# A change to a kernel

A Trainium2 kernel in raw Bass. Each change is traced through the code before it is run; then its result is given, and at the end why.

## The inputs

From the reference program:

~~~python
D_MODEL = 1024
BATCH = 1
SEQ = 256
DEPTH = 1
MLA_HEADS = 8
MLA_Q_RANK = 384
MLA_KV_RANK = 256
MLA_NOPE = 64
MLA_ROPE = 32
MLA_V = 64
ROPE_BASE = 10000.0
DIFF_HEADS = 4
DIFF_D = 64
IN_SPLITS = (MLA_Q_RANK, MLA_KV_RANK, MLA_ROPE,
             2 * DIFF_HEADS * DIFF_D, 2 * DIFF_HEADS * DIFF_D, DIFF_HEADS * 2 * DIFF_D)
IN_WIDTH = sum(IN_SPLITS)
IN_OFFSETS = tuple(int(v) for v in np.cumsum(IN_SPLITS)[:-1])
REL_BUCKETS = 32
REL_MAX_DIST = 128
MEM_LEN = 256
MEM_HEADS = 4
MEM_HEAD_DIM = D_MODEL // MEM_HEADS
D_FF = 2816
Q_BLOCK = 128
ALPHA = (2.0 * DEPTH) ** 0.25
BETA = (8.0 * DEPTH) ** -0.25
LN_EPS = 1e-5
RMS_EPS = 1e-6
DEPTH_2 = 2
HEAD_DIM = 64
N_HEADS = D_MODEL // HEAD_DIM
HEADS_A = (N_HEADS * 3) // 8
HEADS_B = N_HEADS // 4
HEADS_C = N_HEADS - HEADS_A - HEADS_B
D_A = HEADS_A * HEAD_DIM
D_B = HEADS_B * HEAD_DIM
D_C = HEADS_C * HEAD_DIM
D_MIX = D_A + D_B + D_C
D_PROJ = 2 * D_A + 2 * D_B + 3 * D_C
CONV_A_WIDTH = 31
CONV_C_WIDTH = 3
def setup_inputs(seed=0):
    out = dict(first_inputs(seed))
    for name, value in second_inputs(seed + 1).items():
        if name != "x":
            out[name + "_2"] = value
    for name, value in third_inputs(seed + 2).items():
        if name != "x":
            out[name + "_3"] = value
    return out
def setup_inputs(seed=0):
    import zlib
    import numpy as np
    out = dict(_drawn_inputs(seed))
    spreads = {}
    factors = {'q_norm_g': 8.0,
     'kv_norm_g': 8.0,
     'lam_q1': 3.017,
     'lam_k1': 4.56,
     'lam_q2': 2.973,
     'lam_k2': 4.108,
     'diff_norm_g': 3.338,
     'b_gate': 4.084,
     'norm1_g_3': 8.0,
     'q_norm_g_3': 8.0,
     'k_norm_g_3': 8.0,
     'conv_b_3': 8.0,
     'd_skip_3': 200.0,
     'ssd_norm_g_3': 8.0,
     'norm2_g_3': 8.0,
     'w_peer_q_3': 3.755,
     'peer_keys1_3': 3.769,
     'peer_keys2_3': 3.819,
     'peer_u_3': 4.098,
     'peer_v_3': 3.735}
    for name, (base, spread) in spreads.items():
        noise = np.random.default_rng([zlib.crc32(name.encode()), seed]).standard_normal(out[name].shape)
        drawn = base * np.exp(spread * noise) if base else spread * noise
        out[name] = __import__('jax').numpy.asarray(drawn.astype(out[name].dtype))
    for name, factor in factors.items():
        out[name] = (out[name] * factor).astype(out[name].dtype)
    return out
~~~

## The kernel

This version passes the check below. Parts that the changes do not touch are left out, as marked.

~~~python
import math
from contextlib import ExitStack
import numpy as np
import concourse.bass as bass
from concourse import mybir
from concourse.alu_op_type import AluOpType as ALU
F32 = mybir.dt.float32
F32R = mybir.dt.float32r
U32 = mybir.dt.uint32
ACT = mybir.ActivationFunctionType
AX = mybir.AxisListType
P = 128
D = 1024
SEQ = 256
NT = SEQ // P
# ... lines 16 to 18 left out
RING = 4
# ... lines 20 to 37 left out
NKEY = 128
class Stage:
    def __init__(self, kind, slot, tile, cols, ends, split, widths=(), nk=0):
        self.kind, self.slot, self.tile, self.cols, self.split = kind, slot, tile, cols, split
# ... lines 42 to 46 left out
def plan():
    stages = {}
    slot = tile = 0
# ... lines 50 to 52 left out
        slot, tile = slot + len(cols), tile + len(ends)
    def tok(name, nk, widths, split=True):
# ... lines 55 to 61 left out
    def rows(name, nk, split=False):
        add(name, "rows", [SLOT] * nk, [nk, nk], split)
    def feat(name, ntile, split=True):
# ... lines 65 to 101 left out
    cols, order, run_end, count = [], [], [], [0, 0]
# ... lines 103 to 114 left out
STAGES, NSLOT, COLS, ORDER, RUN_END = plan()
# ... lines 116 to 123 left out
K_ID, K_UT, K_IOTA = 0, 128, 256
# ... lines 125 to 139 left out
NA, NB = 24, 12
N0 = NA + NB
def peer_up(f):
    return f if f <= N0 else N0 + 1 + 3 * (f - N0 - 1) if f <= 2 * N0 else 4 * N0 + 1 + 2 * (f - 2 * N0 - 1)
def peer_down(f):
    if f < N0:
        return N0 + 1 + 3 * f + 2
    if f < 2 * N0:
        return N0 + 1 + 3 * (f - N0) + 1
    return 2 * NKEY - 1 if f == NKEY - 1 else 4 * N0 + 1 + 2 * (f - 2 * N0) + 1
# ... lines 150 to 153 left out
        slot, c0 = s.slot, 0
# ... lines 155 to 223 left out
        at = 0
# ... lines 225 to 291 left out
def build(nc, wstream, rows, mixrow, cols, diag, consts, relb, keys, x_tok, xT_in, memT_in, ws, out, tbuf):
    ctx = ExitStack()
    with ctx:
# ... lines 295 to 297 left out
        def S(name):
            if name not in sems:
                sems[name] = ctx.enter_context(nc.semaphore(name))
            return sems[name]
        ring = sb("ring", [P, RING, SLOT])
        res = sb("res", [P, NT, D])
# ... lines 304 to 312 left out
        psum = ctx.enter_context(nc.psum_tensor("psum", [P, 8, HALF], F32))
        ident, ut, iota = kc[:, K_ID:K_ID + P], kc[:, K_UT:K_UT + P], kc[:, K_IOTA:K_IOTA + P]
# ... lines 315 to 336 left out
        def wait_lin(eng, g):
            if g > 0:
                for t in range(NT):
                    eng.wait_ge(S(f"lin_out{t}"), g)
# ... lines 341 to 352 left out
        class Splitter:
# ... lines 354 to 356 left out
            def one(self, o, turn=0):
                eng, s = self.eng, self.slots[o]
                w = COLS[s]
                raw, hi = ring[:, s % RING, 0:w], wpair[:, 0, o % PAIRS, 0:w]
                if self.high:
                    eng.wait_ge(S(f"loaded{s % RING}"), 16 * (s // RING + 1) + 16 * (LOOP // RING) * turn)
                    if o >= PAIRS:
                        eng.wait_ge(S("w_used"), o - PAIRS + 1 + LOOP * turn)
                    eng.copy(hi, raw).then_inc(S("w_hi"), 1)
                else:
                    eng.wait_ge(S("w_hi"), o + 1 + LOOP * turn)
                    eng.tensor_tensor(wpair[:, 1, o % PAIRS, 0:w], raw, hi.bitcast(F32), ALU.subtract)\
                       .then_inc(S("w_lo"), 1)
# ... lines 370 to 401 left out
        class Chain:
            def __init__(self, eng, name):
                self.eng, self.sem, self.n = eng, S(name), 0
            def mark(self, ins):
                ins.then_inc(self.sem, 1)
                self.n += 1
            def wait(self, but=0):
                if self.n > but:
                    self.eng.wait_ge(self.sem, self.n - but)
            def __call__(self, ins):
                self.mark(ins)
                self.wait()
# ... lines 414 to 477 left out
        def pe_feat(pe, name, src, after=None, middle=None, between=lambda i: None, where=None):
# ... lines 479 to 499 left out
        def pe_transpose(pe, name, srcs, ready=None, first=0):
            for i, group in enumerate(srcs, first):
# ... lines 502 to 506 left out
                for j, src in enumerate(group):
                    r = src.shape[-1]
                    mm = pe.transpose(psum[0:r, 6 + q % 2, j * P:(j + 1) * P], src, ident)
# ... lines 510 to 576 left out
        def pe_ffn(pe, name):
# ... lines 578 to 592 left out
            def down(f, i=0):
# ... lines 594 to 598 left out
                for nn in range(2):
                    for t in range(NT):
                        products(pe, bank(s.tile + nn, t), [hpair[:, a, (f0 + f) % 2, tt(t)] for a in (0, 1)],
                                 part(w, slice(nn * HALF, (nn + 1) * HALF)), f == 0, False,
                                 "down_done" if nn + t == 2 else None)
                hold(slot)
            body, head = LOOP // 3, 2
            turns = (n - head - 1) // body
# ... lines 607 to 610 left out
            with pe.Fori(0, turns) as i:
                for f in range(head, head + body):
                    up(f + 1, i)
                    down(f, i)
            for f in range(head + turns * body, n - 1):
                up(f + 1)
# ... lines 617 to 625 stand in the diff
                products(pe, bank(s.tile + nn, t), [hpair[:, a, (h + j) % 2, tt(t)] for a in (0, 1)],
                         part(ws_[j], slice(nn * HALF, (nn + 1) * HALF)), False, j == 1,
                         f"lin_done{t}" if j == 1 else None)
            for slot in slots:
                hold(slot)
        H0 = FT0["peer"]
        D0 = H0 - 2 * (H0 // NF)
        def pe_peer_up(pe, f, i=0, step=0, ks=range(KD)):
            s = STAGES["peer"]
            slot = s.slot + peer_up(f)
            if ks[0] == 0:
                pe.wait_ge(S("hid_act"), H0 + f - 1 + step * i)
# ... lines 638 to 646 left out
        def pe_peer_down(pe, h, f, i=0, step=0):
            s = STAGES["peer"]
            slot = s.slot + peer_down(f)
            w = weights(pe, slot, i)
            pe.wait_ge(S("hid_out"), H0 + h + 1 + step * i)
            for nn in range(2):
                for t in range(NT):
                    products(pe, bank(s.tile + nn, t), [hpair[:, a, h % 2, tt(t)] for a in (0, 1)],
                             part(w, slice(nn * HALF, (nn + 1) * HALF)), h == 0, False,
                             "down_done" if nn + t == 2 else None)
            hold(slot)
        def pe_peer(pe):
            def round3(k, i=0):
                pe_peer_up(pe, N0 + 1 + k, i, 4)
                pe_peer_down(pe, 2 * k, N0 + k, i, 8)
                pe_peer_down(pe, 2 * k + 1, k, i, 8)
            def round2(f, i=0):
                pe_peer_up(pe, f + 1, i, 6)
                pe_peer_down(pe, f, f, i, 6)
            pe_peer_up(pe, N0)
            for k in range(4):
                round3(k)
            with pe.Fori(0, N0 // 4 - 2) as i:
                for k in range(4, 8):
                    round3(k, i)
            for k in range(N0 - 4, N0):
                round3(k)
            with pe.Fori(0, (NKEY - 2 - 2 * N0) // 6) as i:
                for f in range(2 * N0, 2 * N0 + 6):
# ... lines 676 to 682 stand in the diff
            return small[:, 512 + (f % 2) * SEQ:512 + (f % 2 + 1) * SEQ]
        def loop_tiles(eng, split, name, step):
            n, per = NF, 3
            o = ORDER[STAGES[name].slot][1]
            body, head = LOOP // per, 2
            turns = (n - head - 1) // body
            def turn(f, i=0):
                step(f, i)
                if f < n - 1:
                    for k in range(per * (f + 1), per * (f + 2)):
                        split.one(o + k, i)
# ... lines 694 to 696 left out
            with eng.Fori(0, turns) as i:
                for f in range(head, head + body):
                    turn(f, i)
            for f in range(head + turns * body, n):
# ... lines 701 to 731 left out
        def act_peer(act, split):
            o = ORDER[STAGES["peer"].slot][1]
            def gelu(f, read, i=0, step=0):
                act.wait_ge(S("hid_done"), H0 + f + 1 + step * i)
                if read is not None:
                    act.wait_ge(S("hid_out"), read)
                act.activation(gated(f), psum[:, 4 + f % 2, 0:SEQ], ACT.Gelu).then_inc(S("hid_act"), 1)
            def consumed(f):
                return H0 + 2 * (f - 2 - N0) + 1 if f < 2 * N0 + 2 else H0 + f - 1
            def round3(k, i=0, slots=3):
                f = N0 + 1 + k
                gelu(f, consumed(f) + 8 * i if k > 0 else None, i, 4)
                for j in range(slots):
                    split.one(o + N0 + 4 + 3 * k + j, i)
            def round2(f, i=0, slots=2):
                gelu(f + 1, consumed(f + 1) + 6 * i, i, 6)
                for j in range(slots):
                    split.one(o + 4 * N0 + 1 + 2 * (f + 1 - 2 * N0) + j, i)
            gelu(N0, None)
            split.to(o + N0 + 4)
            for k in range(4):
                round3(k)
            with act.Fori(0, N0 // 4 - 2) as i:
                for k in range(4, 8):
                    round3(k, i)
            for k in range(N0 - 4, N0):
                round3(k, 0, 3 if k < N0 - 1 else 2)
            round2(2 * N0)
            turns = (NKEY - 3 - 2 * N0) // 6
# ... lines 761 to 768 stand in the diff
                return H0 + k + 1 + (max(0, k - NA) if k < N0 else NB)
            def weight(f):
                return wexp[:, :, bass.ds(f - NA, 1)].rearrange("p s o -> p (s o)")
            def fresh_tile(k, h, i, wi, hi, step):
                f = N0 + k
                dve.wait_ge(S("hid_act"), H0 + f + 1 + step * i)
# ... lines 775 to 778 left out
                dve_halves(dve, h, whole(h), H0 + h + 1 + hi * i)
            def early_tile(k, i, wi):
# ... lines 781 to 790 left out
                dve_halves(dve, h, src, H0 + h + 1 + 8 * i)
            def round3(k, i=0):
                wi = 4 if k + 1 < NA else 8
                for j in range(2):
                    split.one(o + N0 + 4 + 3 * k + j, i)
                fresh_tile(k + 1, 2 * k + 2, i, wi, 8, 4)
                early_tile(k + 1, i, wi)
                split.one(o + N0 + 6 + 3 * k, i)
            def round2(f, i=0, slots=2):
                fresh_tile(f - N0, f, i, 6, 6, 6)
                for j in range(slots):
                    split.one(o + 4 * N0 + 1 + 2 * (f + 1 - 2 * N0) + j, i)
            split.to(o + N0 + 4)
# ... lines 804 to 813 left out
            for k in range(N0 - 5, N0 - 1):
                round3(k)
            for j in range(2):
                split.one(o + N0 + 4 + 3 * (N0 - 1) + j)
            turns = (NKEY - 2 - 2 * N0) // 6
            with dve.Fori(0, turns) as i:
                for f in range(2 * N0, 2 * N0 + 6):
                    round2(f, i)
            for f in range(2 * N0 + 6 * turns, NKEY):
                round2(f, 0, 2 if f < NKEY - 2 else NKEY - 1 - f)
# ... lines 824 to 837 left out
        def halves(h):
            return slice(h * HALF, (h + 1) * HALF)
        class Rows:
            def __init__(self, dve, chain, stage, scale):
                self.dve, self.chain, self.s, self.scale = dve, chain, STAGES[stage], scale
            def add(self, t, h):
                r = res[:, t, halves(h)]
                self.dve.wait_ge(S(f"lin_done{t}"), self.s.tile + h + 1)
                self.dve.scalar_tensor_tensor(out=r, in0=bank(self.s.tile + h, t), scalar=self.scale, in1=r, op0=ALU.mult,
                                              op1=ALU.add).then_inc(S(f"lin_out{t}"), 1)
            def added(self, t, h=1):
                self.dve.wait_ge(S(f"lin_out{t}"), self.s.tile + h + 1)
            def stats(self, t, h):
                self.added(t, h)
                self.chain.mark(self.dve.bn_stats(bst[:, t, 6 * h:6 * h + 6], res[:, t, halves(h)]))
            def spread(self, t, eps):
                self.chain.wait()
# ... lines 855 to 859 left out
            def rms(self, name, t, h, dst):
                self.dve.scalar_tensor_tensor(out=dst[:, t, halves(h)], in0=res[:, t, halves(h)],
                                              scalar=rstd[:, t:t + 1], in1=row_of(name)[:, halves(h)], op0=ALU.mult,
                                              op1=ALU.mult).then_inc(S("normed"), 1)
            def layer(self, name, t, h):
                r, row = res[:, t, halves(h)], row_of(name)
                self.chain(self.dve.scalar_tensor_tensor(out=r, in0=r, scalar=mv[:, t, 0:1], in1=row[:, halves(h)],
                                                         op0=ALU.subtract, op1=ALU.mult))
                self.dve.scalar_tensor_tensor(out=r, in0=r, scalar=rstd[:, t:t + 1], in1=row[:, D:][:, halves(h)],
# ... lines 869 to 871 left out
            def row_used(self, name):
                self.normed(name, 1)
                self.dve.nop().then_inc(S("row_used"), 1)
        def dve_rms(dve, rows, name, joint):
# ... lines 876 to 880 left out
            rows.added(0)
# ... lines 882 to 885 left out
        def dve_rms_last(dve, rows, name):
            rows.added(1)
# ... lines 888 to 915 left out
        def act_sqrt(act, name):
            i = NORMS.index(name)
            act.activation(spare, eps_col, ACT.Sqrt)
            for t in range(NT):
                one = slice(t, t + 1)
                if name in LAYER:
                    act.wait_ge(S("norm_ms"), 2 * LAYER.index(name) + t + 1)
                    act.activation(sd[:, one], ms[:, one], ACT.Sqrt).then_inc(S("norm_sd"), 1)
                    continue
                for h in range(2):
                    if name in BEFORE:
                        act.wait_ge(S("normed"), 4 * NORMS.index(BEFORE[name]) + 2 * t + h + 1)
                    else:
                        act.wait_ge(S(f"lin_out{t}"), STAGES[SOURCE[name]].tile + h + 1)
                    act.activation(hn[:, t, halves(h)], res[:, t, halves(h)], ACT.Square,
                                   accum_out=ssq[:, t, h:h + 1]).then_inc(S("norm_sq"), 1)
                    act.wait_ge(S("norm_sq"), 4 * RMS.index(name) + 2 * t + h + 1)
                    if h == 0:
                        act.activation(part_ms[:, one], ssq[:, t, 0:1], ACT.Identity, bias=eps_col,
# ... lines 935 to 953 left out
        def conv(eng, chain, pad, acc, tiles, upto, taps, w0, b0=None):
            for k in range(upto):
                for f in tiles:
# ... lines 957 to 962 left out
                    else:
                        chain.wait(len(tiles) - 1)
# ... lines 965 to 981 left out
        def pe_attn(pe, a, piece=lambda i: None):
            n, u = a.units, a.u0
            for i in range(n + 2):
# ... lines 985 to 1001 left out
                if 0 <= j < n:
# ... lines 1003 to 1005 left out
                    for e in range(2):
                        for k in range(a.nk(j)):
                            mm = pe.transpose(psum[:, 6 + j % 2, e * SEQ + k * P:e * SEQ + (k + 1) * P],
                                              pbuf(j)[:, e, k * P:(k + 1) * P], ident)
# ... lines 1010 to 1047 left out
        def dve_attn(dve, chain, a, put, amid=lambda i: None, behind=lambda i: None):
# ... lines 1049 to 1120 left out
        xs = region(0, NT, 2048)
        y3 = region(4096, NT, 2048)
        bT = region(8192, 8, SEQ)
        cT = region(10240, 8, SEQ)
# ... lines 1125 to 1132 stand in the diff
        def zz(t, n, last=19968):
            k = 2 * n + t
            return region(25600 + 512 * k, 512) if k < 6 else region(last + 512 * (k - 6), 512)
        def y_pair(i, a):
# ... lines 1137 to 1143 left out
        sc3 = region(4096, NT, 16, NKEY)
        sc3b = region(8192, NT, 16, NKEY)
# ... lines 1146 to 1164 left out
        wexp = region(0, SEQ, NKEY - NA)
        ga = region(SEQ * (NKEY - NA), NA, SEQ)
# ... lines 1167 to 1183 left out
        def bias_mla(dve, chain, i, sc, to):
            m = mask[:, i % 2, 0:sc.shape[-1]].unsqueeze(1).to_broadcast([P, 2, sc.shape[-1]])
# ... lines 1186 to 1192 left out
        def bias_moba(dve, chain, i, sc, to):
# ... lines 1194 to 1197 left out
            chain.wait()
# ... lines 1199 to 1209 left out
        def _(sp):
            for s in range(RING):
                if s == 3:
                    sp.wait_ge(S("x_in3"), 16)
                sp.dma_start(ring[:, s, :], wstream[s]).then_inc(S(f"loaded{s}"), 16)
            def load(s, i=0):
                split, o = ORDER[s - RING]
                sp.wait_ge(S("w_lo" if split else "raw_used"), o + 1 + RING * i)
                sp.dma_start(ring[:, s % RING, :], wstream[s + RING * i]).then_inc(S(f"loaded{s % RING}"), 16)
            s = RING
            while s < NSLOT:
# ... lines 1221 to 1223 left out
                turns = (end - s) // RING
                if turns > 1:
                    with sp.Fori(0, turns) as i:
                        for p in range(RING):
                            load(s + p, i)
                    s += turns * RING
# ... lines 1230 to 1238 stand in the diff
            split = Splitter(pool)
            pool.memset(relx, NEG).then_inc(S("relx"), 1)
            pool.wait_ge(S("w_lo"), 8)
            pool.dma_start(kc[:, :], consts[:, 0:384]).then_inc(S("c_base"), 16)
            pool.dma_start(res[:, :, :], x_tok.rearrange("b (t p) d -> p (b t) d", p=P)).then_inc(S("x_res"), 16)
# ... lines 1244 to 1249 left out
            pool.dma_start(mixp, mixrow.to_broadcast([P, 1024])).then_inc(S("c_mixp"), 16)
            def load_row(name):
# ... lines 1252 to 1254 left out
                pool.dma_start(par[:, m % 2, :], rows[m:m + 1, :].to_broadcast([P, 2048])).then_inc(S(f"row{m % 2}"), 16)
# ... lines 1256 to 1280 left out
            pool.dma_start(distm, consts[:, K_DIST:K_DIST + 512].rearrange("p (t k) -> p t k", t=2)).then_inc(S("c_dist"), 16)
            load_row("ssdn")
            pool.wait_ge(S("moba_done"), 1)
            pool.dma_start(uto, consts[:, K_UTO:K_UTO + 3 * P]).then_inc(S("c_uto"), 16)
# ... lines 1285 to 1291 stand in the diff
                    pool.wait_ge(S("skip3"), NT * m + t + 1)
                    xm = xs[:, t, m * HALF:(m + 1) * HALF].rearrange("p (h d) -> p h d", d=64)
                    dt = tiny[:, 9, 32 * t + 8 * m:32 * t + 8 * m + 8]
                    pool.tensor_tensor(xm, xm, dt.unsqueeze(2).to_broadcast([P, 8, 64]), ALU.mult)\
# ... lines 1296 to 1298 left out
            split.at = ORDER[STAGES["peer"].slot][1]
            pool.wait_ge(S("w_lo"), split.at)
            split.to(split.at + NA + 2)
            wait_tr(pool, Q["peer"] + 2)
# ... lines 1303 to 1309 left out
        def _(pe):
# ... lines 1311 to 1322 left out
            def ln1_between(i):
                if i == 1:
                    pe.wait_ge(S("trow"), 1)
                if i == 2:
                    pe_norm(pe, "ln1", res)
# ... lines 1328 to 1376 left out
            pe_tok(pe, "memv1", of(memT), between=lambda i: pe_norm(pe, "ln2", res) if i == 2 else None)
# ... lines 1378 to 1385 left out
            pe_norm(pe, "ln3", res)
            x_comes("ln3")
            pe_ffn(pe, "ffn1")
            for l in range(2):
# ... lines 1390 to 1443 left out
                for t in range(NT):
                    for f in range(3):
                        mm = pe.matmul(psum[:, 4 + t, f * P:(f + 1) * P], cacc[:, f, tt(t)], ident, start=False,
# ... lines 1447 to 1473 left out
            def xs_groups(n):
                if 2 <= n <= 5:
                    m = n - 2
                    pe.wait_ge(S("silu3"), m + 1)
                    for i in range(2):
# ... lines 1479 to 1481 left out
                        for j in range(4):
                            mm = pe.transpose(psum[:, 6 + q % 2, j * P:(j + 1) * P],
                                              cvb[:, m % 2, 2 * i + j % 2, tt(j // 2)], ident)
# ... lines 1485 to 1498 left out
            pe.wait_ge(S("segs"), 1)
            pe.wait_ge(S("ssd_consts"), 1)
# ... lines 1501 to 1513 left out
            for i in range(SSD_H + 2):
                if i in (2, 3):
                    gate_piece(i - 2)
                if i < SSD_H:
# ... lines 1518 to 1521 left out
                        pe.matmul(psum[:, 6 + g % 2, 0:256], bT[:, g, 0:P], cT[:, g, :], start=True, stop=True)
                        pe.matmul(psum[:, 6 + g % 2, 256:384], bT[:, g, P:2 * P], cT[:, g, P:2 * P], start=True,
                                  stop=True).then_inc(S("cb_done"), 1)
# ... lines 1525 to 1531 stand in the diff
                h = i - 2
                if h >= 0:
                    g, m = h // 4, ebuf[:, h % 4, :]
# ... lines 1535 to 1548 left out
            def y_group(i):
# ... lines 1550 to 1554 left out
                for j in range(4):
                    c = 2 * i + j // 2
                    mm = pe.transpose(psum[:, 6 + q % 2, j * P:(j + 1) * P], y3[:, j % 2, c * P:(c + 1) * P], ident)
# ... lines 1558 to 1564 left out
            for k in range(16):
# ... lines 1566 to 1571 left out
                for nn in range(2):
                    for t in range(NT):
                        products(pe, bank(s.tile + nn, t), [xpair[:, a, k % 8, tt(t)] for a in (0, 1)],
                                 part(w, halves(nn)), k == 0, False)
# ... lines 1576 to 1579 left out
            for nn in range(2):
                for t in range(NT):
                    for j in range(2):
                        products(pe, bank(s.tile + nn, t), [xpair[:, a, 6 + j, tt(t)] for a in (0, 1)],
                                 part(w[j], halves(nn)), False, j == 1, f"lin_done{t}" if j == 1 else None)
# ... lines 1585 to 1612 left out
            pe_transpose(pe, "peer", [[sel[:, a, t, :] for a in (0, 1) for t in range(NT)],
                                      [sel[:, 2, t, :] for t in range(NT)]])
            wait_lin(pe, STAGES["peer"].tile)
# ... lines 1616 to 1632 left out
        def _(act):
# ... lines 1634 to 1636 left out
            def lin(name, t, put, ns=None):
                s = STAGES[name]
                for n in range(s.ntile) if ns is None else ns:
                    split.cover(name, n)
                    act.wait_ge(S(f"lin_done{t}"), s.tile + n + 1)
                    put(n, bank(s.tile + n, t)).then_inc(S(f"lin_out{t}"), 1)
# ... lines 1643 to 1722 left out
            for l in range(2):
# ... lines 1724 to 1740 left out
                for t in range(NT):
                    act.wait_ge(S(f"lin_done{t}"), s.tile + 1)
                    act.activation(buv[:, t, :], bank(s.tile, t), ACT.Gelu_apprx_tanh).then_inc(S(f"lin_out{t}"), 1)
# ... lines 1744 to 1761 left out
            for n in range(s.ntile):
# ... lines 1763 to 1766 left out
                if n < 4:
                    for t in range(NT):
                        act.wait_ge(S(f"lin_out{t}"), s.tile + n + 1)
                        act.activation(sq3[:, t, c], qkv[:, t, c], ACT.Square).then_inc(S("qk_sq"), 1)
            def gates(name, ns=(0, 1)):
                s = STAGES[name]
                for n in ns:
                    split.cover(name, n)
                    for t in range(NT):
# ... lines 1776 to 1778 left out
                        act.activation(g3[:, t, n * HALF:(n + 1) * HALF], bank(s.tile + n, t),
                                       ACT.Sigmoid).then_inc(S(f"lin_out{t}"), 1)
# ... lines 1781 to 1841 left out
            for t in range(NT):
# ... lines 1843 to 1845 left out
                copy(g3[:, t, 0:HALF], bank(s.tile, t)).then_inc(S(f"lin_out{t}"), 1)
# ... lines 1847 to 1850 left out
            act.wait_ge(S("segs"), 1)
# ... lines 1852 to 1874 left out
            for t in range(NT):
                act.wait_ge(S(f"lin_done{t}"), s.tile + 2)
                act.activation(g3[:, t, HALF:D], bank(s.tile, t), ACT.Sigmoid).then_inc(S(f"lin_out{t}"), 1)
# ... lines 1878 to 1902 left out
            o = ORDER[STAGES["peer"].slot][1]
            def early(f):
                act.wait_ge(S("hid_done"), H0 + f + 1)
# ... lines 1906 to 1915 left out
            tr("peer", 2, lambda i, b: (selT[:, 2 * i:2 * i + 2 - i, :],
# ... lines 1917 to 1926 left out
            wait_tr(act, Q["peer"] + 2)
# ... lines 1928 to 1942 left out
        def _(dve):
# ... lines 1944 to 1946 left out
            def lin(name, t, put, ns=None):
                s = STAGES[name]
                for n in range(s.ntile) if ns is None else ns:
                    split.cover(name, n)
                    dve.wait_ge(S(f"lin_done{t}"), s.tile + n + 1)
# ... lines 1952 to 1960 stand in the diff
                dve.wait_ge(S("x_hi"), i + 1)
                dve.tensor_tensor(xpair[:, 1, 2 * i:2 * i + 2, :], x32[:, 2 * i:2 * i + 2, :],
                                  xpair[:, 0, 2 * i:2 * i + 2, :].bitcast(F32), ALU.subtract).then_inc(S("x0_lo"), 1)
# ... lines 1964 to 1982 left out
            chain.wait()
# ... lines 1984 to 1986 left out
            chain.wait()
# ... lines 1988 to 2001 left out
            chain.wait()
            dve.nop().then_inc(S("c_normed"), 1)
# ... lines 2004 to 2017 left out
            dve.nop().then_inc(S("lam_sum"), 1)
# ... lines 2019 to 2028 left out
            for t in range(NT):
                rope(ckv[:, t, 256:272], ckv[:, t, 272:288], *angles[t], rtmp[:, 0, :], rtmp[:, 8, :])
                chain(copy(km[:, t, :, 64:96], ckv[:, t, 256:288].unsqueeze(1).to_broadcast([P, 8, 32])))
            lin("qb", 1, lambda n, b: copy(qm[:, 1, 4 * n:4 * n + 4, :].rearrange("p h a -> p (h a)"), b[:, 0:384]))
            wait_lin(dve, STAGES["qb"].tile + 2)
            for t in range(NT):
                c8, s8 = (a.unsqueeze(1).to_broadcast([P, 8, 16]) for a in angles[t])
# ... lines 2036 to 2042 left out
            dve.nop().then_inc(S("roped"), 1)
            split.begin("gate", 2)
            wait_row(dve, "bgate")
            def gate_out(n, b):
                g = STAGES["gate"].tile + n
                c = slice(n * HALF, (n + 1) * HALF)
                for t in range(NT):
                    dve.wait_ge(S(f"lin_done{t}"), g + 1)
                    dve.tensor_tensor(gate[:, t, c], b(t), row_of("bgate")[:, c], ALU.add).then_inc(S(f"lin_out{t}"), 1)
                if n % 2 == 1:
                    wait_lin(dve, g + 1)
                    dve.nop().then_inc(S("gate_sum"), 1)
# ... lines 2055 to 2062 left out
            def scaled(j, o, to, dv):
                return dve.tensor_tensor(to, o[:, 0:2 * dv].rearrange("p (e d) -> p e d", e=2),
                                         rsum[:, j % 4, :].unsqueeze(2).to_broadcast([P, 2, dv]), ALU.mult)
# ... lines 2066 to 2081 left out
            chain.wait()
# ... lines 2083 to 2085 left out
            chain.wait()
            chain(dve.tensor_scalar(gst[:, 0:8], gst[:, 0:8], 1.0 / P, RMS_EPS, ALU.mult, ALU.add))
            dve.nop().then_inc(S("od_ms"), 1)
# ... lines 2089 to 2091 left out
            for t in range(NT):
                od = om[:, t, 512:1024].rearrange("p (h d) -> p h d", h=4)
                chain(dve.tensor_tensor(od, od, grs[:, 4 * t:4 * t + 4].unsqueeze(2).to_broadcast([P, 4, P]), ALU.mult))
                chain(dve.scalar_tensor_tensor(out=od, in0=od, scalar=1.0 - LAM_INIT,
                                               in1=mixp[:, 640:768].unsqueeze(1).to_broadcast([P, 4, P]),
                                               op0=ALU.mult, op1=ALU.mult))
            dve.nop().then_inc(S("om_ready"), 1)
            gate_out(3, lambda t: bank(STAGES["gate"].tile + 3, t))
            dve.nop().then_inc(S("row_used"), 1)
# ... lines 2101 to 2103 left out
            for name in ("upm", "upd"):
                s = STAGES[name]
                dve.wait_ge(S("gate_ready"), 1 + (name == "upd"))
                for n in range(2):
                    split.cover(name, n)
                    for t in range(NT):
                        c = slice(n * HALF, (n + 1) * HALF)
                        dve.wait_ge(S(f"lin_done{t}"), s.tile + n + 1)
                        if name == "upm":
                            dve.tensor_tensor(mix[:, t, c], bank(s.tile + n, t), gate[:, t, c], ALU.mult)\
                               .then_inc(S(f"lin_out{t}"), 1)
                        else:
                            g = gate[:, t, D + n * HALF:D + (n + 1) * HALF]
                            dve.tensor_tensor(g, bank(s.tile + n, t), g, ALU.mult).then_inc(S(f"lin_out{t}"), 1)
                            dve.wait_ge(S(f"lin_out{t}"), s.tile + n + 1)
                            chain(dve.tensor_tensor(mix[:, t, c], mix[:, t, c], g, ALU.add))
            dve.nop().then_inc(S("mixed"), 1)
# ... lines 2121 to 2133 left out
            dve.nop().then_inc(S("mo_ready"), 1)
# ... lines 2135 to 2139 left out
            dve.nop().then_inc(S("ws_free"), 1)
# ... lines 2141 to 2168 left out
            for l in range(2):
# ... lines 2170 to 2191 left out
                def layer_stats(src, cols, sig):
                    for t in range(NT):
                        chain.mark(dve.bn_stats(bst[:, t, 0:6], src(t)))
                    chain.wait()
                    for t in range(NT):
                        chain.mark(dve.bn_aggr(mv[:, t, :], bst[:, t, 0:6]))
                    chain.wait()
                    chain(dve.tensor_scalar(gst[:, cols], mv[:, :, 1], LN_EPS, None, ALU.add))
                    dve.nop().then_inc(S(sig), 1)
                def layer_rows(src, out_, g, b, cols, sig):
# ... lines 2202 to 2206 left out
                    chain.wait()
# ... lines 2208 to 2211 left out
                    chain.wait()
# ... lines 2213 to 2226 left out
                dve.nop().then_inc(S("v_normed"), 1)
# ... lines 2228 to 2241 left out
                dve.nop().then_inc(S("c_pad"), 1)
# ... lines 2243 to 2252 left out
                chain.wait()
                dve.nop().then_inc(S(f"tr_out{q % 2}"), 1)
                dve.nop().then_inc(S("b_mixed"), 1)
# ... lines 2256 to 2260 left out
                dve.nop().then_inc(S("c_ready"), 1)
# ... lines 2262 to 2264 left out
                chain.wait()
                dve.nop().then_inc(S("conv_a"), 1)
# ... lines 2267 to 2269 left out
                dve.nop().then_inc(S("row_used"), 1)
                dve.nop().then_inc(S("a_normed"), 1)
                if l == 0:
                    dve.nop().then_inc(S("ws_free"), 1)
# ... lines 2274 to 2284 left out
            rows.added(0)
            rows.rstd("final", 0)
            rows.rms("final", 0, 0, res)
            rows.rms("final", 0, 1, res)
            rows.added(1)
            rows.rstd("final", 1)
            rows.rms("final", 1, 0, res)
            rows.rms("final", 1, 1, res)
# ... lines 2293 to 2300 left out
            dve.nop().then_inc(S("row_used"), 1)
# ... lines 2302 to 2314 left out
            chain.wait()
            chain(dve.tensor_scalar(tiny[:, 0, :], tiny[:, 0, :], 1.0 / 64, RMS_EPS, ALU.mult, ALU.add))
            dve.nop().then_inc(S("qk_ms"), 1)
# ... lines 2318 to 2320 left out
            for b in range(4):
                sc_, c = (0.125, 0) if b < 2 else (1.0, 64)
                heads = [qkv[:, t, b * HALF:(b + 1) * HALF].rearrange("p (h d) -> p h d", d=64) for t in range(NT)]
                for t in range(NT):
                    r0 = 32 * t + 8 * b
                    chain.mark(dve.tensor_tensor(heads[t], heads[t], tiny[:, 2, r0:r0 + 8].unsqueeze(2)
                                                 .to_broadcast([P, 8, 64]), ALU.mult))
                chain.wait()
                for t in range(NT):
                    chain.mark(dve.scalar_tensor_tensor(out=heads[t], in0=heads[t], scalar=sc_,
                                                        in1=hrow[:, c:c + 64].unsqueeze(1).to_broadcast([P, 8, 64]),
# ... lines 2332 to 2334 left out
                chain.wait()
                dve.nop().then_inc(S("qk_normed"), 1)
# ... lines 2337 to 2356 left out
            dve.nop().then_inc(S("moba_done"), 1)
            tr("oa3", 4, into(oaT))
            s = STAGES["atto"]
            for n in range(2):
                for t in range(NT):
                    c = slice(n * HALF, (n + 1) * HALF)
                    dve.wait_ge(S(f"lin_done{t}"), s.tile + n + 1)
                    dve.tensor_tensor(mix3[:, t, c], bank(s.tile + n, t), g3[:, t, c], ALU.mult)\
                       .then_inc(S(f"lin_out{t}"), 1)
# ... lines 2366 to 2369 left out
            for t in range(NT):
                dve.wait_ge(S(f"lin_done{t}"), s.tile + 1)
                dve.tensor_tensor(T(0)[:, 32 * t:32 * t + 32], bank(s.tile, t)[:, 0:32], hrow[:, 128:160], ALU.add)\
                   .then_inc(S(f"lin_out{t}"), 1)
# ... lines 2374 to 2377 left out
            dve.nop().then_inc(S("dt_arg"), 1)
            chain.mark(dve.memset(cbuf[:, 0, :, 0:3], 0.0))
            chain(dve.memset(cbuf[:, 1, :, 0:3], 0.0))
            dve.nop().then_inc(S("pads"), 1)
            dve.wait_ge(S("dt_exp"), 2)
            chain(dve.tensor_scalar(T(4), T(3), 1.0, None, ALU.add))
            dve.nop().then_inc(S("dt_one"), 1)
# ... lines 2385 to 2393 left out
            for t in range(NT):
# ... lines 2395 to 2397 left out
                chain.mark(dve.scalar_tensor_tensor(
                    out=T(2 * t).rearrange("p (a h) -> p a h", a=2), in0=T(9)[:, c].unsqueeze(1).to_broadcast([P, 2, 32]),
                    scalar=-1.0, in1=T(11)[:, 0:32].unsqueeze(1).to_broadcast([P, 2, 32]), op0=ALU.mult, op1=ALU.mult))
            chain.wait()
            dve.nop().then_inc(S("steps"), 1)
            def skip_term(m):
                wait_tr(dve, Q["xs"] + 2 * m + 2)
                c = slice(m * HALF, (m + 1) * HALF)
                for t in range(NT):
                    dve.tensor_tensor(y3[:, t, c].rearrange("p (h d) -> p h d", d=64),
                                      xs[:, t, c].rearrange("p (h d) -> p h d", d=64),
                                      hrow[:, 192 + 8 * m:200 + 8 * m].unsqueeze(2).to_broadcast([P, 8, 64]),
                                      ALU.mult).then_inc(S("skip3"), 1)
            s = STAGES["xbc"]
            for n in range(s.ntile):
# ... lines 2413 to 2422 left out
                for k in range(1, SSD_CONV):
                    for f in range(4):
                        if k == 1:
                            dve.wait_ge(S("tap3"), 4 * n + f + 1)
                        else:
                            chain.wait(3)
# ... lines 2429 to 2431 left out
                        chain.mark(dve.scalar_tensor_tensor(out=acc, in0=src, scalar=w, in1=acc, op0=ALU.mult,
                                                            op1=ALU.add))
                    if k == 2:
                        split.step()
# ... lines 2436 to 2446 stand in the diff
            dve.wait_ge(S("c_uto"), 16)
            dve.wait_ge(S("skip3"), 8)
            for i in range(SSD_H + 5):
# ... lines 2450 to 2475 left out
            dve.nop().then_inc(S("y_ms"), 1)
# ... lines 2477 to 2480 left out
            for b in range(4):
                c = slice(b * HALF, (b + 1) * HALF)
                for t in range(NT):
                    yt = y3[:, t, c].rearrange("p (g d) -> p g d", g=2)
                    chain.mark(dve.tensor_tensor(yt, yt, gst[:, 8 * t + 2 * b:8 * t + 2 * b + 2].unsqueeze(2)
                                                 .to_broadcast([P, 2, 256]), ALU.mult))
                chain.wait()
# ... lines 2488 to 2491 left out
                chain.wait()
                dve.nop().then_inc(S("y_normed"), 1)
            dve.nop().then_inc(S("row_used"), 1)
# ... lines 2495 to 2503 left out
            for n in range(2):
                for t in range(NT):
                    c = slice(n * HALF, (n + 1) * HALF)
                    dve.wait_ge(S(f"lin_done{t}"), s.tile + n + 1)
                    dve.tensor_tensor(g3[:, t, c], bank(s.tile + n, t), g3[:, t, c], ALU.mult)\
                       .then_inc(S(f"lin_out{t}"), 1)
                    dve.wait_ge(S(f"lin_out{t}"), s.tile + n + 1)
                    chain(dve.tensor_tensor(mix3[:, t, c], mix3[:, t, c], g3[:, t, c], ALU.add))
                dve.nop().then_inc(S("mix3"), 1)
# ... lines 2513 to 2516 left out
            def top16(units, between=lambda: None):
                for v, ix, a, b in units:
                    chain.mark(dve.max(v[:, 0:8], a))
                chain.wait()
# ... lines 2521 to 2524 left out
                chain.wait()
# ... lines 2526 to 2528 left out
                chain.wait()
# ... lines 2530 to 2532 left out
                chain.wait()
# ... lines 2534 to 2558 left out
            for t in range(NT):
                v = v16[:, t].rearrange("p (h b) k -> p h b k", b=2)
                vp = v16p[:, t].rearrange("p (h b) k -> p h b k", b=2)
                for a0, na, nb, off in ((0, 1, 16, 0), (1, 3, 8, 16), (4, 4, 4, 40), (8, 8, 1, 56)):
                    chain.mark(dve.tensor_tensor(
                        cand[:, t, :, off:off + na * nb].rearrange("p h (a b) -> p h a b", a=na),
                        vp[:, :, 0, a0:a0 + na].unsqueeze(3).to_broadcast([P, 8, na, nb]),
                        v[:, :, 1, 0:nb].unsqueeze(2).to_broadcast([P, 8, na, nb]), ALU.add))
            chain.wait()
# ... lines 2568 to 2573 left out
            for t in range(NT):
                chain.mark(dve.tensor_tensor(candb[:, t, :, 0:16], cv[:, t], cv[:, t, :, 0:1].to_broadcast([P, 8, 16]),
                                             ALU.subtract))
            chain.wait()
            for t in range(NT):
                chain.mark(copy(cv[:, t], candb[:, t, :, 0:16]))
            chain.wait()
            dve.nop().then_inc(S("top_shift"), 1)
# ... lines 2582 to 2595 left out
            for half, rank in enumerate((caf, cbf)):
                for a in range(PEER_K):
                    chain.mark(dve.scalar_tensor_tensor(
                        out=picks[:, a], in0=rank, scalar=float(a),
                        in1=keys_[:, :, :, half, a:a + 1].to_broadcast([P, NT, PEER_H, PEER_K]),
                        op0=ALU.is_equal, op1=ALU.mult))
                chain.wait()
# ... lines 2603 to 2607 left out
            for t in range(NT):
                chain.mark(dve.tensor_tensor(sel[:, 2, t, :].rearrange("p (h k) -> p h k", h=8), cv[:, t],
                                             gsm[:, t, :].unsqueeze(2).to_broadcast([P, 8, 16]), ALU.mult))
            chain.wait()
            dve.nop().then_inc(S("selected"), 1)
            tr("peer", 2, lambda i, b: (selT[:, 2 * i:2 * i + 2 - i, :],
                                        b[:, 0:512 - 256 * i].rearrange("p (c s) -> p c s", s=SEQ)))
            wait_tr(dve, Q["peer"] + 2)
# ... lines 2616 to 2625 left out
            o = ORDER[STAGES["peer"].slot][1]
# ... lines 2627 to 2630 left out
            dve.wait_ge(S("hid_act"), H0 + NA)
# ... lines 2632 to 2639 left out
                    split.to(o + NA + 3 + n // 5)
            dve.wait_ge(S("w_out"), SEQ // 4)
            dve_peer(dve, split)
            rows = Rows(dve, chain, "peer", 1.0)
# ... lines 2644 to 2652 stand in the diff
    x = {k: np.asarray(v) for k, v in inputs.items()}
    arrays = {
        "wstream": pack_stream(x),
        "rows": pack_rows(x),
# ... lines 2657 to 2661 left out
        "keys": np.ascontiguousarray(np.stack([x["peer_keys1_3"][0], x["peer_keys2_3"][0]], axis=1)
                                     .transpose(3, 0, 1, 2).reshape(P, 2 * PEER_H, NKEY)),
# ... lines 2664 to 2676 left out
~~~

## The check

Each version is built for the chip and then run in the instruction-level simulator with its race detector on. The run must end, and the outputs must be finite and agree with the reference within bounds. A version can fail by a data race, a semaphore race, a deadlock, NaN or inf, wrong values, a read of memory that it has not written, or a refusal by the build. The simulator fills memory that was never written with NaN and refuses most reads of bytes that still belong to an earlier tile. The race detector takes semaphore waits and drains, with what follows from them, as order. Queue order serves between TensorE's matmuls and transposes, except in the row-tile case below; on another engine it does not order a compute instruction's write after an earlier compute instruction's read, whatever the distance. It also counts as data races, when nothing orders them, two engines on one PSUM bank and 32-partition quadrant, reads included; two matmuls from different row tiles of one tiling mode into one bank and quadrant; and two Pool instructions in which different Q7 cores both read or both write the same 16 partitions, the cores being counted from each operand's start partition. A wait on an engine's compute instruction covers its earlier compute instructions. Most reads of SBUF or PSUM bytes last written under another tensor's name are refused, padding included.

## Change 1, to the kernel above

~~~diff
--- before.py
+++ after.py
@@ -617,9 +617,11 @@
                 if f < n - 2:
                     down(f)
             pe_last_downs(pe, s, f0 + n - 2, [s.slot + down_slot(n - 2), s.slot + down_slot(n - 1)])
-        def pe_last_downs(pe, s, h, slots):
+        BY_TOKENS = ((0, 0, 0), (0, 1, 0), (0, 0, 1), (0, 1, 1), (1, 0, 0), (1, 0, 1), (1, 1, 0), (1, 1, 1))
+        BY_BLOCK = [(t, nn, j) for j in range(2) for t in range(NT) for nn in range(2)]
+        def pe_last_downs(pe, s, h, slots, order=BY_TOKENS):
             ws_ = []
-            for t, nn, j in ((0, 0, 0), (0, 1, 0), (0, 0, 1), (0, 1, 1), (1, 0, 0), (1, 0, 1), (1, 1, 0), (1, 1, 1)):
+            for t, nn, j in order:
                 if (t, nn) == (0, 0):
                     ws_.append(weights(pe, slots[j]))
                     pe.wait_ge(S("hid_out"), h + j + 1)
@@ -676,7 +678,7 @@
                     round2(f, i)
             pe_peer_up(pe, NKEY - 1)
             s = STAGES["peer"]
-            pe_last_downs(pe, s, H0 + NKEY - 2, [s.slot + peer_down(NKEY - 2), s.slot + peer_down(NKEY - 1)])
+            pe_last_downs(pe, s, H0 + NKEY - 2, [s.slot + peer_down(NKEY - 2), s.slot + peer_down(NKEY - 1)], BY_BLOCK)
         def whole(f):
             return small[:, (f % 2) * SEQ:(f % 2 + 1) * SEQ]
         def gated(f):
@@ -761,8 +763,10 @@
             with act.Fori(0, turns) as i:
                 for f in range(2 * N0 + 1, 2 * N0 + 7):
                     round2(f, i)
-            for f in range(2 * N0 + 1 + 6 * turns, NKEY - 1):
-                round2(f, 0, 2 if f < NKEY - 2 else 1)
+            for f in range(2 * N0 + 1 + 6 * turns, NKEY - 2):
+                round2(f)
+            split.one(o + 2 * NKEY - 1)
+            gelu(NKEY - 1, consumed(NKEY - 1))
         def dve_peer(dve, split):
             o = ORDER[STAGES["peer"].slot][1]
             def whole_count(k):
@@ -1125,8 +1129,8 @@
         cbuf = region(12288, 2, 4, 259)
         cvb = region(14400, 2, 4, SEQ)
         flat_h = hpair[:, :, :, :].rearrange("p a b s -> p (a b s)")
-        segs, after_ut, ident_r, pick_row = (flat_h[0:64, 0:384], flat_h[:, 384:512], flat_h[:, 512:640],
-                                             flat_h[0:64, 640:672])
+        segs, after_ut, ident_r, pick_row = (flat_h[:, 0:384], flat_h[:, 384:512], flat_h[:, 512:640],
+                                             flat_h[:, 640:672])
         ebuf = region(17216, 4, 384)
         tiny = region(18752, 13, 64)
         uto = region(19584, 3 * P)
@@ -1230,9 +1234,12 @@
                 for p in range(s, end):
                     load(p)
                 s = end
-            sp.wait_ge(S("final_ready"), 1)
-            sp.dma_start(out.rearrange("b (t p) d -> p (b t) d", p=P), res[:, :, :]).then_inc(S("stored"), 16)
-            sp.wait_ge(S("stored"), 16)
+            y = out.rearrange("b (t p) d -> p (b t) d", p=P)
+            for t in range(NT):
+                for h in range(2):
+                    sp.wait_ge(S(f"lin_out{t}"), STAGES["peer"].tile + h + 1)
+                    sp.dma_start(y[:, t, halves(h)], res[:, t, halves(h)]).then_inc(S("stored"), 16)
+            sp.wait_ge(S("stored"), 64)
         @block.gpsimd
         def _(pool):
             chain = Chain(pool, "pool_step")
@@ -1285,7 +1292,7 @@
             load_row("norm2")
             pool.tensor_scalar(after_ut, ut, 1.0, -NEG, ALU.subtract, ALU.mult)
             pool.tensor_copy(ident_r, ident)
-            pool.tensor_tensor(pick_row, ident[0:64, 0:32], ident[0:64, 32:64], ALU.add).then_inc(S("ssd_consts"), 1)
+            pool.tensor_tensor(pick_row, ident[:, 0:32], ident[:, 32:64], ALU.add).then_inc(S("ssd_consts"), 1)
             pool.wait_ge(S("steps"), 1)
             for m in range(4):
                 for t in range(NT):
@@ -1525,7 +1532,7 @@
                     if i >= 2:
                         pe.wait_ge(S("sexp"), i - 1)
                     b = psum[:, 4 + i % 2, :]
-                    pe.matmul(b[:, 0:384], pick_row[:, i:i + 1].to_broadcast([64, P]), segs, start=True, stop=False)
+                    pe.matmul(b[:, 0:384], pick_row[:, i:i + 1].to_broadcast([P, P]), segs, start=True, stop=False)
                     pe.matmul(b.rearrange("p (c s) -> p c s", s=P)[:, 0:3:2, :], ident_r,
                               after_ut.unsqueeze(1).to_broadcast([P, 2, P]), start=False, stop=True)\
                       .then_inc(S("rowsum"), 1)
@@ -1952,9 +1959,6 @@
                     put(n, bank(s.tile + n, t)).then_inc(S(f"lin_out{t}"), 1)
             def tr(name, n, dst):
                 out_transpose(dve, copy, 1, name, n, dst)
-            def finish():
-                chain.wait()
-                dve.nop().then_inc(S("final_ready"), 1)
             chain(dve.memset(eps_col, RMS_EPS))
             for i in range(4):
                 split.to(min(i, 1))
@@ -2436,11 +2440,12 @@
                 chain.wait()
                 dve.nop().then_inc(S("conv3"), 1)
             dve.wait_ge(S("acum"), 1)
+            chain.mark(copy(segs[64:128, :], ident[64:128, 0:1].to_broadcast([64, 384])))
             chain.mark(dve.tensor_scalar(T(12), psum[:, 4, 0:64], -1.0, None, ALU.mult))
-            chain(copy(segs[:, 0:256], psum[0:64, 5, 0:256]))
+            chain(copy(segs[0:64, 0:256], psum[0:64, 5, 0:256]))
             chain(dve.tensor_tensor(segs[32:64, 0:256], psum[32:64, 5, 0:256], segs[32:64, 0:256].bitcast(F32),
                                     ALU.subtract))
-            copy(segs[:, 256:384], segs[:, P:256].bitcast(F32)).then_inc(S("segs"), 1)
+            copy(segs[0:64, 256:384], segs[0:64, P:256].bitcast(F32)).then_inc(S("segs"), 1)
             split.cover("gssd", 0)
             dve.wait_ge(S("z_silu"), 2)
             chain.wait()
@@ -2644,9 +2649,6 @@
             for t in range(NT):
                 for h in range(2):
                     rows.add(t, h)
-            rows.added(0)
-            rows.added(1)
-            finish()
 def kernel(**inputs):
     import concourse.bacc as bacc
     from concourse.bass_utils import run_bass_kernel_spmd
~~~

### Trace

1. The hunks, in order.
- `pe_last_downs` gains an `order` argument; `BY_BLOCK` has j outermost. Touches `hid_out`, `lin_done{t}`, `bank(s.tile + nn, t)`.
- `pe_peer` passes `BY_BLOCK`.
- `act_peer`: the last `split.one` moves ahead of the last `gelu`. Touches `w_hi`, `w_used`, `loaded*`, `hid_done`.
- `segs` and `pick_row` grow from 64 to 128 partitions of `flat_h`.
- SP: one store after `final_ready` becomes four stores, each after `lin_out{t}`; `stored` is awaited at 64.
- Pool writes `pick_row` on 128 partitions.
- The row-sum matmul contracts over 128 partitions.
- `finish` is deleted.
- DVE: a new copy into `segs[64:128, :]`; the other copies are sliced to `0:64`.
- `rows.added(0)`, `rows.added(1)` and `finish()` are removed.

2. `BY_BLOCK` as (t, nn, j): (0,0,0), (0,1,0), (1,0,0), (1,1,0), (0,0,1), (0,1,1), (1,0,1), (1,1,1). The test `(t, nn) == (0, 0)` fires at entries 1 and 5, so `ws_[0]` and `ws_[1]` are appended, and `hid_out` awaited, before first use. Each bank receives j=0 then j=1, stop on j=1. `lin_done0` rises at nn=0 then nn=1, and `lin_done1` likewise, which matches `Rows.add` waiting for `s.tile + h + 1`. DVE reads `bank(s.tile, 0)` while TensorE writes three other banks. The FFN call keeps `BY_TOKENS`.

3. `act_peer` counts. N0 = 36, NKEY = 128, turns = (128 − 3 − 72)//6 = 8, so the loop covers f = 73..120 and the tail starts at 121. Before: f = 121..125 with two slots, then f = 126 with gelu(127) and one slot, o + 145 + 2·55 = o + 255. After: f = 121..125, then `split.one(o + 255)`, then gelu(127). The work and the counts are unchanged.

4. Can the earlier split block gelu(127) for ever? `one(o+255)` waits for `loaded` and for `w_used` ≥ o + 256 − PAIRS. The load of that slot needs `w_lo` of slot 251, which is down(124), issued by DVE in round2(124) after tile 124, which needs gelu(124), not gelu(127). Slots near the end: up(126) = 252, up(127) = 254, down(125) = 253, down(126) = 145 + 108 + 1 = 254 by the formula. This clashes with up(127), so it is recomputed: up(f) = 145 + 2(f − 73) gives up(126) = 251, up(127) = 253; down(f) = 146 + 2(f − 72) gives down(125) = 252, down(126) = 254; down(127) is 2·NKEY − 1 = 255. Slot 251 is therefore up(126), split by DVE in round2(124) (145 + 2·53 = 251), still independent of gelu(127).
TensorE's order is up(126), down(125), up(127), then the last downs. Without gelu(127) it can finish all slots through 253. Slots 254 and 255 are held only after both are used, so the passing code already needs both pairs live, PAIRS ≥ 2. Then the wait needs at most o + 254 holds, slots through 253, and up(127) needs `hid_act` only for f − 1. No cycle forms. The value of PAIRS is left out.

5. The new copy: `copy(segs[64:128, :], ident[64:128, 0:1].to_broadcast([64, 384]))`. Column 0 of the identity is zero on partitions 64..127, so zeros are written. Input and output both start at partition 64, one SBUF input. It is marked on the chain, and the following `chain(copy(segs[0:64, 0:256], ...))` waits for all marks before the instruction that increments `segs`. TensorE's `pe.wait_ge(S("segs"), 1)` thus covers it.
Earlier users of these `hpair` bytes: the last TensorE reads of `hpair` in the FFN downs. The copy follows `dve.wait_ge(S("acum"), 1)`, which guards DVE's reads of PSUM banks 4 and 5; a TensorE increment there covers the earlier matmuls. The incrementing line is left out. `ident` is only read at this point.

6. Values. `pick_row[p, i]` = ident[p, i] + ident[p, 32 + i], which is zero for p ≥ 64. Rows 64..127 contribute 0·0, both finite and both written under `hpair`: `segs` columns 0:384 by the copy of step 5, `pick_row` columns 640:672 by Pool. The sum equals the old 64-row sum. The broadcast `[P, P]` stationary operand has 128 partitions, as `segs` does. Both matmuls into `psum[:, 4 + i % 2]` now span the full row range.

7. Pool: `tensor_copy(ident_r, ident)` reads `kc` on partitions 0..127, and the new `tensor_tensor` reads `kc` on 0..127. All operands start at partition 0, so core k serves partitions 16k..16k+15 in both and no two cores share a slice. The written columns 384:512, 512:640, 640:672 are disjoint. TensorE waits on `ssd_consts`, incremented by the last of the three, which covers the earlier two.

8. The stores. Let T be `STAGES["peer"].tile`. The removed waits were DVE's `lin_out0` ≥ T + 2, `lin_out1` ≥ T + 2, `chain.wait()`, and SP's `final_ready`. SP now waits `lin_out{t}` ≥ T + h + 1, the count that `Rows.add(t, h)` produces on its own instruction, as `added` shows. Trip (0,0) waits T + 1 and reads `res[:, 0, 0:512]`; meanwhile `add(0, 1)` writes columns 512:1024, disjoint. Trip (1,1) waits T + 2 on `lin_out1`. Only DVE increments these in this stage, in order. The four DRAM slices of `y` are disjoint and cover the output.

9. Four DMAs share `stored`. The Trainium skill, "DMA: Bandwidth & Descriptors", warns that with several DMAs on one semaphore an intermediate multiple of 16 can be met by a mix of increments. The single wait is for 64 = 4 × 16, the full total, which needs every increment. No intermediate value is awaited.

10. The dropped `chain.wait()` in `finish`: earlier DVE instructions are covered by SP's wait on `lin_out1` ≥ T + 2, the increment of the last DVE instruction. `finish` has no other printed caller; the diff removes the definition, the one call and the one wait on `final_ready` together.

11. Weighing. No certain fault was met. The riskiest new access is the write to `segs[64:128, :]` over bytes earlier read as `hpair`, closed by `dve.wait_ge(S("acum"), 1)` before it and the chain wait after it. Next is the reordered split, whose waits resolve without gelu(127) for PAIRS ≥ 2. The remaining doubt lies in unprinted lines: the dtype of `hpair` for the new copy and the source of `acum`. The version is expected to pass.

Verdict before the run: it passes the check (chance of passing: 85 in 100).

### Result

The version passed the check. It also gave the right result on a Trainium2 chip.

## Why change 1 passed

A near version failed with a data race:

~~~text
RaceCondition: Serialization hazard (Pool instruction with Q7 core 4 reading SBUF partitions 64-79 then Pool instruction with Q7 core 0 reading SBUF partitions 64-79): the earlier instruction is Pool instruction #44 and engine Pool is only synchronized with Pool instructions through #5 when the current instruction issues; two Q7 cores both reading, or both writing, the same 16 SBUF partitions at the same time can corrupt data and hang the Pool engine (seen on trn2 hardware). Make the Pool engine wait for the earlier instruction's completion before it issues the current one.
Earlier instruction:
[cut]
~~~

From that version to this one:

~~~diff
--- before.py
+++ after.py
@@ -1293,5 +1293,4 @@
             pool.tensor_scalar(after_ut, ut, 1.0, -NEG, ALU.subtract, ALU.mult)
             pool.tensor_copy(ident_r, ident)
-            pool.tensor_copy(segs[64:128, :], ident[64:128, 0:1].to_broadcast([64, 384]))
             pool.tensor_tensor(pick_row, ident[:, 0:32], ident[:, 32:64], ALU.add).then_inc(S("ssd_consts"), 1)
             pool.wait_ge(S("steps"), 1)
@@ -2442,4 +2441,5 @@
                 dve.nop().then_inc(S("conv3"), 1)
             dve.wait_ge(S("acum"), 1)
+            chain.mark(copy(segs[64:128, :], ident[64:128, 0:1].to_broadcast([64, 384])))
             chain.mark(dve.tensor_scalar(T(12), psum[:, 4, 0:64], -1.0, None, ALU.mult))
             chain(copy(segs[0:64, 0:256], psum[0:64, 5, 0:256]))
~~~

The riskiest addition is the zero fill of `segs[64:128, :]`, added along with the row-sum matmul's contraction over 128 partitions. The near version issued it on Pool, directly after `pool.tensor_copy(ident_r, ident)`, with no wait between them.

The check states the deciding rule, and the message repeats all but its last clause: two Pool instructions race, when nothing orders them, if different Q7 cores both read the same 16 partitions, the cores being counted from each operand's start partition. A full-range read such as `tensor_copy(ident_r, ident)` gives partitions 64-79 to core 4. The operand `ident[64:128, 0:1]` starts at 64, so core 0 takes 64-79. That fits the message; the instruction text is cut, so #44 is likely one of the two full-range instructions before the fill.

This version issues the fill on DVE: `chain.mark(copy(segs[64:128, :], ...))`. The three unwaited Pool instructions then all start at partition 0, the widened `pick_row` write included, so no two cores share a slice. The next `chain(copy(segs[0:64, 0:256], ...))` waits for the fill before the copy that increments `segs`, which TensorE awaits. The near version on a chip: not run.

The trace in hindsight. The forecast was right. Step 7 decided it: all Pool operands start at partition 0; step 5 ordered the DVE fill before `segs` rises. Step 4 first gave "up(126) = 252, up(127) = 254, down(125) = 253"; the true values are 251, 253 and 252, corrected within the step. It also first called slot 251 down(124), which is slot 250; slot 251 is up(126), as the step then says. Step 4 inferred PAIRS ≥ 2 from a left-out value, and step 5 assumed a left-out TensorE increment of `acum`. The pass settles both, and the `hpair` dtype doubt of step 11: no deadlock, race or refusal arose.

To carry over. When adding a Pool instruction whose operands start at a nonzero partition, map cores from each operand's start and compare with unwaited Pool neighbours touching those partitions, reads included.
